# A change to a kernel

A Trainium2 kernel in raw Bass. Each change is traced through the code before it is run; then its result is given, and at the end why.

## The inputs

From the reference program:

~~~python
D_MODEL = 1024
BATCH = 1
SEQ = 1024
DEPTH = 1
PLE_DIM = 256
HG_WIDTH = D_MODEL // 2
HG_KDIM = 128
HG_HEADS = HG_WIDTH // HG_KDIM
HG_VDIM = HG_WIDTH // HG_HEADS
HG_CHUNK = 64
FOX_WIDTH = D_MODEL // 2
FOX_HDIM = 64
FOX_HEADS = FOX_WIDTH // FOX_HDIM
FOX_BLOCK = 128
D_FF = 4 * D_MODEL
N_IN = 4 * HG_WIDTH + 3 * FOX_WIDTH + FOX_HEADS + 2 * D_MODEL
LN_EPS = 1e-5
RMS_EPS = 1e-6
DEEPNORM_ALPHA = (2.0 * DEPTH) ** 0.25
DEEPNORM_BETA = (8.0 * DEPTH) ** -0.25
kernel_name = "hybrid_hgrn2_fox_deepnorm_block"
_drawn_inputs = setup_inputs
def setup_inputs(seed: int = 0) -> dict:
    key = jax.random.key(seed)
    ks = jax.random.split(key, 20)
    f32 = jnp.float32
    nrm = lambda k, shape, s: jax.random.normal(k, shape, f32) * s
    beta = DEEPNORM_BETA
    return {
        "x": nrm(ks[0], (BATCH, SEQ, D_MODEL), 1.0),
        "p": nrm(ks[1], (DEPTH, BATCH, SEQ, PLE_DIM), 1.0),
        "ln0_g": 1.0 + nrm(ks[2], (D_MODEL,), 0.02),
        "ln0_b": nrm(ks[3], (D_MODEL,), 0.02),
        "w_in": nrm(ks[4], (DEPTH, D_MODEL, N_IN), D_MODEL ** -0.5),
        "hg_lb": nrm(ks[5], (DEPTH + 1, HG_WIDTH), 1.0),
        "hg_norm_g": 1.0 + nrm(ks[6], (DEPTH, HG_WIDTH), 0.02),
        "fox_fb": jnp.linspace(1.0, 4.0, FOX_HEADS, dtype=f32)[None, :] + nrm(ks[7], (DEPTH, FOX_HEADS), 0.1),
        "w_a": nrm(ks[8], (DEPTH, HG_WIDTH, D_MODEL), beta * HG_WIDTH ** -0.5),
        "w_b": nrm(ks[9], (DEPTH, FOX_WIDTH, D_MODEL), beta * FOX_WIDTH ** -0.5),
        "w_o": nrm(ks[10], (DEPTH, D_MODEL, D_MODEL), beta * D_MODEL ** -0.5),
        "ln1_g": 1.0 + nrm(ks[11], (DEPTH, D_MODEL), 0.02),
        "ln1_b": nrm(ks[12], (DEPTH, D_MODEL), 0.02),
        "w_ff1": nrm(ks[13], (DEPTH, D_MODEL, D_FF), beta * D_MODEL ** -0.5),
        "w_ff2": nrm(ks[14], (DEPTH, D_FF, D_MODEL), beta * D_FF ** -0.5),
        "w_pg": nrm(ks[15], (DEPTH, D_MODEL, D_MODEL), D_MODEL ** -0.5),
        "w_p": nrm(ks[16], (DEPTH, PLE_DIM, D_MODEL), beta * PLE_DIM ** -0.5),
        "ln2_g": 1.0 + nrm(ks[17], (DEPTH, D_MODEL), 0.02),
        "ln2_b": nrm(ks[18], (DEPTH, D_MODEL), 0.02),
    }
def setup_inputs(seed=0):
    import zlib
    import numpy as np
    out = dict(_drawn_inputs(seed))
    spreads = {}
    factors = {'ln0_g': 2.819,
     'ln0_b': 2.917,
     'hg_lb': 6.58,
     'hg_norm_g': 30.343,
     'ln1_g': 7.846,
     'ln1_b': 8.111,
     'ln2_g': 23.703,
     'ln2_b': 23.957,
     'fox_fb': 2.685,
     'w_pg': 3.901}
    for name, (base, spread) in spreads.items():
        noise = np.random.default_rng([zlib.crc32(name.encode()), seed]).standard_normal(out[name].shape)
        drawn = base * np.exp(spread * noise) if base else spread * noise
        out[name] = __import__('jax').numpy.asarray(drawn.astype(out[name].dtype))
    for name, factor in factors.items():
        out[name] = (out[name] * factor).astype(out[name].dtype)
    return out
~~~

## The kernel

This version passes the check below. Parts that the changes do not touch are left out, as marked.

~~~python
from contextlib import ExitStack
import numpy as np
import concourse.bass as bass
from concourse import mybir
F32 = mybir.dt.float32
F32R = mybir.dt.float32r
BF16 = mybir.dt.bfloat16
U8 = mybir.dt.uint8
ALU = mybir.AluOpType
ACT = mybir.ActivationFunctionType
P = 128
S = 1024
D = 1024
KD = D // P
TT = S // P
HALF = 512
HG = 512
NHG = 4
FX = 512
NFX = 8
NPAIR = 4
# ... lines 22 to 29 left out
C_FQ, C_FK, C_FV, C_FF = 2048, 2560, 3072, 3584
C_GA, C_GB = 3592, 4616
CHUNKS = []
def _plan():
    add = CHUNKS.append
# ... lines 35 to 40 left out
        add(("in", C_HQ + 128 * (n + 1)))
        add(("in", C_HF + 128 * (n + 1)))
# ... lines 43 to 56 stand in the diff
    for m in range(8):
        add(("ab", 128 * m))
    for _ in range(2):
# ... lines 60 to 65 left out
C_VFX = 20
# ... lines 67 to 72 left out
SPARE = 2
WHI, WLO = 3, 7
XHI, XLO = 11, 19
PG_X, PG_G0, PG_B0 = 27, 38, 39
# ... lines 77 to 85 stand in the diff
PG_MIX = 11
PG_R, PG_G1, PG_B1, PG_PTH, PG_PTL, PG_PRAW = (19, 20, 51), 21, 22, 23, 25, 19
# ... lines 88 to 90 left out
EARLY_SLOT = [(10, 4), (8, 5), (10, 4), (10, 4)]
# ... lines 92 to 95 left out
SLOT = {1: 11, 2: 12, 5: 8, 6: 5, 3: 9, 7: 21, 4: 22}
# ... lines 97 to 102 left out
FW_SLOT = [(0, 1), (2, 3), (11, 12), (8, 5), (9, 21), (22, 19)]
PG_RS = 31
# ... lines 105 to 111 stand in the diff
    LAST_IN[_c] = max([b for b in range(_c) if PARTS[b] == PARTS[_c]], default=None)
HI_BY_ACT = range(C_O + 4, C_O + 16)
HG_LEAD = 12
NPG, NPAIRS = 4, 20
# ... lines 116 to 123 left out
AT = {e: n for n, e in enumerate(SEQ)}
DONE = {e: 2 * NPG + n + 1 for n, e in enumerate(SEQ)}
# ... lines 126 to 161 left out
def block_kernel(nc, x, p, ln0_g, ln0_b, w_in, hg_lb, hg_norm_g, fox_fb, w_a, w_b, w_o, ln1_g, ln1_b,
                 w_ff1, w_ff2, w_pg, w_p, ln2_g, ln2_b, c_ident, c_causal, c_masks,
                 h_scratch, c_scratch, pw_scratch, acc_scratch, act_scratch, out):
    with ExitStack() as ctx:
        sb = lambda name, shape, dt: ctx.enter_context(nc.sbuf_tensor(name, shape, dt))
        sem = lambda name: ctx.enter_context(nc.semaphore(name))
# ... lines 168 to 179 left out
        def F(page, off=0, n=1024):
            t, at = f32_pages[page + off // 1024]
            return t[:, at + off % 1024:at + off % 1024 + n]
        def R(page, off=0, n=1024):
            t, at = f32r_pages[page]
            return t[:, at + off:at + off + n]
        ident = sb("ident", [P, P], F32)
# ... lines 187 to 203 left out
        nmx = sb("nmx", [P, 2, 1], F32)
        psm = sb("psm", [P, 4, 1], F32)
        rinv = sb("rinv", [P, 2, 1], F32)
        dense = [ctx.enter_context(nc.psum_tensor(f"dense{i}", [P, 2 * HALF], F32)) for i in range(2)]
        mixA = ctx.enter_context(nc.psum_tensor("mixA", [P, 2 * HALF], F32))
        mixB = ctx.enter_context(nc.psum_tensor("mixB", [P, 2 * HALF], F32))
# ... lines 210 to 217 left out
        w_hi, w_hi_act, w_split = sem("w_hi"), sem("w_hi_act"), sem("w_split")
        mm_done = sem("mm_done")
# ... lines 220 to 223 left out
        v_ready = sem("v_ready")
# ... lines 225 to 227 left out
        eb_exp, qe_ready = sem("eb_exp"), sem("qe_ready")
        kd_sub, kd_exp, kd_ready, kt_turned, kt_done = (
            sem("kd_sub"), sem("kd_exp"), sem("kd_ready"), sem("kt_turned"), sem("kt_done"))
# ... lines 231 to 234 left out
        fq_ready, fk_ready = sem("fq_ready"), sem("fk_ready")
        c_lin, c_abs, c_log, c_ready, c_stored = (
            sem("c_lin"), sem("c_abs"), sem("c_log"), sem("c_ready"), sem("c_stored"))
        negc_in = [sem("negc_in0"), sem("negc_in1")]
        qk_done, x_ready, nmx_ready, p_ready, p_turned, pt_done, pv_done, o_ready = (
# ... lines 240 to 246 stand in the diff
        mix_ready = sem("mix_ready")
        pe_in, pe_turned, pe_hi, pe_split = sem("pe_in"), sem("pe_turned"), sem("pe_hi"), sem("pe_split")
# ... lines 249 to 269 left out
        fw_in, acc_in, AFTER_X = x_in[0:6], x_in[6:8], 16
        early_in, fr_in, AFTER_W0, AFTER_EARLY = w0_landed, w0_landed, 32, 64
# ... lines 272 to 277 stand in the diff
            SET.append((1 - SET[-1] if SET else 0) if on is None else on)
            BANK.append(0)
            earlier = [j for j in range(len(FREED)) if SET[j] == SET[-1]]
            BEFORE.append(earlier[-1] if earlier else None)
            for c in range(chunk - 3, chunk + 1) if name[0] in ("vhg", "vfx") else (chunk,):
                USED_BY[c] = len(FREED)
            FREED.append(freed)
            CHUNK_OF.append(chunk)
        for t in range(TT):
            job(("vhg", t), C_VHG + 3, (v_ready, t + 1))
        job(("f", 0), 4, (f_exp, 1))
        job(("q", 0), 5, (q_ready, 1))
        for n in range(NHG):
            c = 6 + 3 * n
            job(("g", n), c, (gate_ready, n + 1))
            if n < NHG - 1:
                job(("q", n + 1), c + 1, (q_ready, n + 2))
# ... lines 295 to 308 stand in the diff
            job(("B", m), C_AB + m, (b_used, m + 1))
        for h in range(2):
            for m in range(KD):
                job(("mix", h, m), C_O + 8 * h + m, (mix_ready, 8 * h + m + 1))
        for m in range(KD):
            job(("pw", m), C_PW + m // 4, (pw_ready, m + 1))
# ... lines 315 to 321 stand in the diff
        w_views = {"in": kview(w_in), "o": kview(w_o), "pg": kview(w_pg), "p": kview(w_p),
                   "ff1": kview(w_ff1), "ff2": kview(w_ff2), "a": kview(w_a), "b": kview(w_b)}
# ... lines 324 to 329 stand in the diff
            v = F(page, off, HALF).rearrange("q (a n) -> q a n", n=2 * m)
            return v[:, :, 0:m], v[:, :, m:2 * m], v[:, :, m - 1:m]
# ... lines 332 to 340 left out
        def x_part(i, k, lo):
# ... lines 342 to 347 left out
        def slot_half(q, i, lo, view_=None):
# ... lines 349 to 365 left out
        def _(sp):
            def load_chunk(c):
                kind, at = CHUNKS[c][0], CHUNKS[c][-1]
# ... lines 369 to 378 left out
                for dst, s in zip(k4, src):
                    if len(s.shape) == 3:
                        dst = dst.rearrange("q (k n) -> q k n", k=s.shape[1])
                    sp.dma_start(dst, s).then_inc(landed, 16)
            def load_negc(hh):
                if hh >= 2:
                    sp.wait_ge(x_ready, 8 * (hh - 1))
                sp.dma_start(F(PG_NEGC[hh % 2]), row(c_scratch[hh, :])).then_inc(negc_in[hh % 2], 16)
            sp.dma_start(F(PG_X), x_t[0]).then_inc(x_in[0], 16)
            for c in range(C_END):
# ... lines 389 to 392 left out
                if c == 5:
                    sp.dma_start(F(PG_T3, 0, P), c_causal).then_inc(consts_in, 16)
                    sp.dma_start(F(PG_T2), c_masks.rearrange("q a n -> q (a n)")).then_inc(consts_in, 16)
                    with nc.allow_non_contiguous_dma(reason="a few hundred words, once"):
# ... lines 397 to 399 left out
                        sp.dma_start(fb[0:NFX, :], fox_fb.rearrange("a h -> h a")).then_inc(cols_in, 16)
                if c == 25:
                    sp.wait_ge(c_ready, 1)
                    sp.dma_start(c_scratch[:, :], F(PG_CROW)[0:NFX, :]).then_inc(c_stored, 16)
# ... lines 404 to 411 stand in the diff
                                 p.rearrange("l a (t q) d -> q (l a t) d", q=P)).then_inc(pe_in, 16)
                    sp.dma_start(F(PG_G1), row(ln1_g[0, :])).then_inc(rows1_in, 16)
# ... lines 414 to 428 left out
            def load_pair(q):
                w, at = (w_views["pg"], 256 * q) if q < NPG else (w_views["ff1"], 256 * (q - NPG))
# ... lines 431 to 435 left out
                for i in range(2):
                    sp.dma_start(as4(F(PG_RW[q % 2] + i)), w[:, 4 * i:4 * i + 4, at:at + 256]).then_inc(rw_in[q % 2], 16)
# ... lines 438 to 448 left out
            def block_of(h, d, m, k):
                at = 256 * d + P * (m - 1)
# ... lines 451 to 510 left out
            last = NPAIRS - 1
# ... lines 512 to 549 left out
        def _(pool):
            for j in (2, 3):
# ... lines 552 to 559 stand in the diff
                elif LAST_IN[c] is not None:
                    pool.wait_ge(mm_done, USED_BY[LAST_IN[c]] + 1)
                elif c == 19:
                    pool.wait_ge(kt_turned, 2 * NHG)
                    pool.wait_ge(y_done, 2 * (NHG - 1))
                elif c == 24:
                    pool.wait_ge(o_done, 2 * NHG)
                if c not in HI_BY_ACT:
                    nc.gpsimd.tensor_copy(R(hi), F(RAW + c % 2)).then_inc(w_hi, 1)
                    pool.wait_ge(w_hi, c - 3 if c < HI_BY_ACT[0] else c - 3 - len(HI_BY_ACT))
                for at in (0, HALF):
                    ins = nc.gpsimd.tensor_tensor(R(lo, at, HALF), F(RAW + c % 2, at, HALF),
                                                  R(hi, at, HALF).bitcast(F32), ALU.subtract)
                ins.then_inc(w_split, 1)
            PT = nc.gpsimd.tensor_tensor
            for t in range(4, TT - 1):
                tt = slice((t - 4) * P, (t - 3) * P)
                pool.wait_ge(t_sum, 3 * (t - 4) + 2)
                PT(tr_all[:, 12:16, tt], x_raw[:, 4:8, tt], tr_all[:, 4:8, tt], ALU.subtract).then_inc(t4_sum, 1)
                for k in range(0, 16, 4):
                    pool.wait_ge(t_hi, t - 3 if t < 6 else 2 + k // 4 + 1)
                    PT(t_lo_all[:, k:k + 4, tt], tr_all[:, k:k + 4, tt], t_hi_all[:, k:k + 4, tt].bitcast(F32),
                       ALU.subtract).then_inc(t_split, 1)
# ... lines 583 to 591 left out
            def weight_sum(q, i):
                pool.wait_ge(rw_in[q % 2], 32 * (q // 2 + 1))
                slot_free(q, i)
                raw = lambda j: as4(F(SLOT[j], HALF, HALF))
# ... lines 596 to 631 left out
            for n, r in enumerate(BY_ACT):
                o = F(PG_OUT + r % 4)
                pool.wait_ge(ln2_z, n + 1)
                for at in (0, HALF):
                    cols = slice(at, at + HALF)
# ... lines 637 to 639 left out
                for at in (0, HALF):
                    cols = slice(at, at + HALF)
# ... lines 642 to 644 left out
        def _(pe):
            mm = nc.tensor.matmul
# ... lines 647 to 665 left out
            def feature_job(name, col, stride, acts_hi, acts_lo, ready=None, cut=halves):
                j = JOB[name]
                begin(j)
                hi, lo = PARTS[CHUNK_OF[j]]
# ... lines 670 to 672 left out
                for k in range(K):
                    if ready is not None:
                        pe.wait_ge(ready[0], ready[1](k))
                    at = col + k * stride
# ... lines 677 to 699 left out
            for t in range(TT + 1):
                if t < TT:
                    dst = (mixA, mixB)[t % 2]
# ... lines 703 to 714 left out
            def hg_step(n, i):
# ... lines 716 to 742 left out
                elif i < 20:
# ... lines 744 to 746 left out
                    pe.wait_ge(v_ready, TT)
# ... lines 748 to 751 left out
                elif i < 22:
                    hf = i - 20
                    pe.wait_ge(st_ready, 2 * n + hf + 1)
                    pe.wait_ge(qe_ready, n + 1)
                    pe.wait_ge(pred_done, 16 * n + 16)
                    for c in range(4 * hf, 4 * hf + 4):
                        o = bankM[2 + hf][:, (c % 4) * P:(c % 4 + 1) * P]
                        ins = mm(o, vtile(PG_VHG, c)[:, n * P:(n + 1) * P], F(PG_S, c * P, P),
                                 start=True, stop=c == 0)
                        if c:
                            ins = mm(o, F(PG_ST, c * P, P), F(PG_T1, c * P, P), start=False, stop=True)
                    ins.then_inc(o_done, 1)
                else:
                    hf = i - 22
                    pe.wait_ge(sq_done, 2 * n + hf + 1)
                    mm(bankM[hf], mean_w[:, :], F(PG_T3, hf * HALF, HALF), start=True,
                       stop=True).then_inc(rms_done, 1)
            def dense_stream(names):
# ... lines 770 to 776 stand in the diff
                    hg_step(*divmod(step - HG_LEAD, 24))
            for _ in stream:
                pass
# ... lines 780 to 841 stand in the diff
                for name, hi, lo, first in (("A", PG_YAH, PG_YAL, 0), ("B", PG_YBH, PG_YBL, 4)):
                    for _ in feature_job((name, m), first * P, P, [R(hi + k) for k in range(4)],
                                         [R(lo + k) for k in range(4)],
                                         (y_split, lambda k: first + k + 1) if m == 0 else None):
# ... lines 846 to 852 stand in the diff
                                                  F(PG_PRAW + t // 4, (t % 4) * PLE + k * P, P), ident[:, :])
                    ins.then_inc(pe_turned, 1)
            def turn_mix(t):
# ... lines 856 to 860 left out
                for k in range(KD):
                    ins = nc.tensor.transpose(mixA[:, k * P:(k + 1) * P], F(PG_MIX + k, t * P, P), ident[:, :])
# ... lines 863 to 892 left out
            def seven(o, page, i):
                for k in range(4):
                    hi, lo = R(page, k * P, P), R(page, HALF + k * P, P)
# ... lines 896 to 946 left out
            def down(w, cols):
# ... lines 948 to 957 left out
                for j in range(8):
# ... lines 959 to 965 left out
                    hi, lo = R(slot[0], j * P, P), R(slot[1], j * P, P)
# ... lines 967 to 991 left out
        def _(act):
            A = nc.scalar.activation
# ... lines 994 to 1011 left out
            def store_values(page, name, t, count):
                done(act, name, t)
                nc.scalar.copy(vtile(page, t), out_of(name, t)[:, 0:HG]).then_inc(v_ready, 1)
# ... lines 1015 to 1028 left out
            def neg_exp(page, sem_, *name):
                done(act, *name)
                A(F(page), out_of(*name)[:, :], ACT.Exp, scale=-1.0).then_inc(sem_, 1)
# ... lines 1032 to 1053 left out
            def scaled_copy(page, sem_, scale, *name):
                done(act, *name)
                nc.scalar.mul(F(page), out_of(*name)[:, :], scale).then_inc(sem_, 1)
            act.wait_ge(lb_mx, 1)
            A(lbt[:, 2:4, :], lbt[:, 0:2, :], ACT.Exp).then_inc(lb_exp, 1)
# ... lines 1059 to 1071 left out
            for n in range(NHG):
                nxt = n + 1
                q_page, b_page = PG_HQ + nxt % 2, PG_HB + nxt % 2
                for hl in range(14):
                    act.wait_ge(ab_sub, 14 * n + hl + 1)
                    ab = F(PG_AB + (hl % 4) // 2, (hl % 2) * HALF, HALF)
                    A(ab, ab, ACT.Exp).then_inc(ab_exp, 1)
                    if hl < 2:
                        act.wait_ge(kt_turned, 2 * n + hl + 1)
                        nc.scalar.copy(F(PG_KT, hl * HALF, HALF), bankM[hl]).then_inc(kt_done, 1)
                    elif hl == 2:
# ... lines 1083 to 1089 stand in the diff
                        sig_exp(q_page, "q", nxt)
                    elif hl == 5:
# ... lines 1092 to 1105 left out
                else:
                    scaled_copy(PG_FK, fk_ready, 1.0, "fk", 0)
                for hf in range(2):
                    act.wait_ge(o_done, 2 * n + hf + 1)
                    A(F(PG_T3, hf * HALF, HALF), bankM[2 + hf], ACT.Square).then_inc(sq_done, 1)
                if nxt < NHG:
# ... lines 1112 to 1115 left out
                for hf in range(2):
                    t3 = F(PG_T3, hf * HALF, HALF)
                    act.wait_ge(rms_done, 2 * n + hf + 1)
                    own_step(A(t3, bankM[hf], ACT.Ln, bias=eps[:, 1:2]))
# ... lines 1120 to 1161 stand in the diff
            for i in range(3, 15):
                sigmoid(G_PAGES[i], gx_exp, "gx", i)
            done(act, "gx", 15)
# ... lines 1165 to 1172 stand in the diff
            nc.scalar.preload_act_table_set("natural_log_exp_and_others")
            def pe_parts():
                for k in range(2):
                    act.wait_ge(pe_turned, k + 1)
                    nc.scalar.copy(R(PG_PTH + k), (mixA, mixB)[k][:, :]).then_inc(pe_hi, 1)
            def h1_high(t):
                cols = slice(t * P, (t + 1) * P)
                mixed = mixB[:, :].rearrange("q (k n) -> q k n", k=KD)
                act.wait_ge(h1_turned, t + 1)
                nc.scalar.copy(x_raw[:, :, cols], mixed).then_inc(h1_raw, 1)
                if t < 4:
                    nc.scalar.copy(b_hi[:, :, cols], mixed).then_inc(h1_hi, 1)
                else:
                    act.wait_ge(h1_raw, t + 1)
                    nc.scalar.copy(b22_hi_all[:, :, (t - 4) * P:(t - 3) * P], x_raw[:, 4:8, cols]).then_inc(b22_hi, 1)
            def t_high(t):
# ... lines 1189 to 1191 left out
                nc.scalar.copy(t_hi_all[:, :, tt], tr_all[:, :, tt]).then_inc(t_hi, 1)
            for h in range(2):
                for m in range(KD):
                    done(act, "mix", h, m)
                    nc.scalar.copy(F(PG_MIX + m, h * HALF, HALF),
                                   out_of("mix", h, m)[:, 0:HALF]).then_inc(mix_ready, 1)
                    c = C_O + 8 * h + m + 4
                    if c in HI_BY_ACT:
                        act.wait_ge(w_landed[c % 2], 32 * (c // 2 - 1))
                        nc.scalar.copy(R(PARTS[c][0]), F(RAW + c % 2)).then_inc(w_hi_act, 1)
# ... lines 1202 to 1272 left out
            for t in (6, 7):
                for n in range(4):
# ... lines 1275 to 1278 left out
                    cols = slice((t - 4) * P, (t - 3) * P)
# ... lines 1280 to 1310 left out
            last = NPAIRS - 1
# ... lines 1312 to 1360 left out
            for r in range(TT):
# ... lines 1362 to 1367 left out
                A(F(PG_OUT + r % 4), dense[r % 2][:, :], ACT.Identity, scale=rstd[:, r % 2, 2:3],
                  bias=rstd[:, r % 2, 1:2]).then_inc(ln2_z, 1)
        @block.vector
        def _(dve):
# ... lines 1372 to 1401 left out
            def low_part(lo_all, hi_all, src, t):
                cols = slice(t * P, (t + 1) * P)
# ... lines 1404 to 1468 left out
            def level_sub(n, hl):
                m, hf = 64 >> (hl // 2), hl % 2
                early, late, mid = level_views(PG_HB + n % 2, hf * HALF, m)
                to_early, to_late, _ = level_views(PG_AB + (hl % 4) // 2, (hl % 2) * HALF, m)
# ... lines 1473 to 1477 left out
            def level_mul(n, hl):
                m, hf = 64 >> (hl // 2), hl % 2
                early, late, _ = level_views(PG_AB + (hl % 4) // 2, (hl % 2) * HALF, m)
# ... lines 1481 to 1491 left out
            def states(n, u):
                dve.wait_ge(upd_done, 2 * n + u + 1)
                last = min(4 * u + 4, TT - 1) - 1
# ... lines 1495 to 1516 left out
            for n in range(NHG):
                for i in range(19):
# ... lines 1519 to 1526 left out
                    if i == 5:
                        dve.wait_ge(eb_exp, n + 1)
                        V.tensor_tensor(F(PG_T1), F(PG_T1), F(PG_HQ + n % 2), ALU.mult).then_inc(qe_ready, 1)
# ... lines 1530 to 1537 left out
                if n < NHG - 1:
# ... lines 1539 to 1542 left out
            z, tmp = F(PG_CROW)[0:NFX, :], F(PG_XP)[0:NFX, :]
            done(dve, "crow")
            V.tensor_scalar(z, out_of("crow")[0:NFX, :], fb[0:NFX, :], None, ALU.add).then_inc(c_lin, 1)
            dve.wait_ge(c_lin, 1)
            V.scalar_tensor_tensor(out=tmp, in0=z, scalar=-1.0, in1=z, op0=ALU.mult, op1=ALU.max).then_inc(c_abs, 1)
            dve.wait_ge(c_log, 1)
            then(V.scalar_tensor_tensor(out=z, in0=z, scalar=0.0, in1=tmp, op0=ALU.min, op1=ALU.subtract))
# ... lines 1550 to 1556 stand in the diff
                    if G % 8 == 0:
                        dve.wait_ge(negc_in[hh % 2], 16 * (hh // 2 + 1))
                    if G == 0:
                        dve.wait_ge(c_ready, 1)
                    if G >= 2:
                        dve.wait_ge(p_turned, G - 1)
                    V.tensor_tensor_reduce(out=F(PG_XP + G % 2, 0, L), in0=mixA[:, 0:L],
                                           in1=F(PG_NEGC[hh % 2], 0, L), scale=1.0, scalar=-3.0e38,
                                           op0=ALU.add, op1=ALU.max,
# ... lines 1566 to 1585 stand in the diff
            for m in range(KD + 1):
                if m < KD:
# ... lines 1588 to 1590 left out
                    done(dve, "A", m)
                    V.tensor_tensor(t1, out_of("A", m)[:, :], F(PG_GA[m]), ALU.mult).then_inc(a_used, 1)
                    done(dve, "B", m)
                    V.tensor_tensor(t2, out_of("B", m)[:, :], F(PG_GB[m]), ALU.mult).then_inc(b_used, 1)
                    dve.wait_ge(b_used, m + 1)
                    V.tensor_tensor(t1, t1, t2, ALU.add).then_inc(m_sum, 1)
                if m >= 1:
                    i = m - 1
                    dve.wait_ge(y_hi, 8 + i + 1)
                    V.tensor_tensor(R(PG_GB[i]), F(PG_M1 + 2 * (i % 2)), R(PG_GA[i]).bitcast(F32),
                                    ALU.subtract).then_inc(m_split, 1)
            for k in range(2):
                dve.wait_ge(pe_hi, k + 1)
                V.tensor_tensor(R(PG_PTL + k), (mixA, mixB)[k][:, :], R(PG_PTH + k).bitcast(F32),
                                ALU.subtract).then_inc(pe_split, 1)
            def h1_low(t):
                mixed = mixB[:, :].rearrange("q (k n) -> q k n", k=KD)
                cols = slice(t * P, (t + 1) * P)
                dve.wait_ge(h1_hi, t + 1)
                V.tensor_tensor(b_lo[:, :, cols], mixed, b_hi[:, :, cols].bitcast(F32), ALU.subtract).then_inc(h1_split, 1)
            def token_sums(t):
                mixed = mixB[:, :].rearrange("q (k n) -> q k n", k=KD)
                cols, tt = slice(t * P, (t + 1) * P), slice((t - 4) * P, (t - 3) * P)
# ... lines 1614 to 1634 left out
            def early_low(e, i):
                hi, lo = R(EARLY_SLOT[e][i - 1], 0, HALF), R(EARLY_SLOT[e][i - 1], HALF, HALF)
# ... lines 1637 to 1677 left out
            def add_up(q, c):
                m, cols = 2 * q + c // 10 - 1, slice((c % 10 - 1) * HALF, (c % 10) * HALF)
# ... lines 1680 to 1699 left out
            def fw_low(w):
                h, i, d = FW[w]
                hi, lo = FW_SLOT[w % 6]
# ... lines 1703 to 1710 left out
            for n, (q, i) in enumerate(SEQ):
                if q < NPG:
                    dve.wait_ge(early_out, 2 * NPG)
                    p1, u5, u2 = half(PG_P1E, q), half(PG_U, 1), half(PG_U, 0)
                    dst = lambda c: pg_half(q, c)
                else:
                    p1, u5, u2 = half(PG_P1, q % 2), half(PG_U5, q % 2), half(PG_U2, q % 2)
                    dst = lambda c: sq_half(q, c)
# ... lines 1719 to 1836 left out
            def last_add(half_, d):
                n = LAST4 + 4 * half_ + d
                cols = slice(half_ * 256, half_ * 256 + 256)
# ... lines 1840 to 1905 left out
~~~

## The check

Each version is built for the chip and then run in the instruction-level simulator with its race detector on. The run must end, and the outputs must be finite and agree with the reference within bounds. A version can fail by a data race, a semaphore race, a deadlock, NaN or inf, wrong values, a read of memory that it has not written, or a refusal by the build. The simulator fills memory that was never written with NaN and refuses most reads of bytes that still belong to an earlier tile. The race detector takes semaphore waits and drains, with what follows from them, as order. Queue order serves between TensorE's matmuls and transposes, except in the row-tile case below; on another engine it does not order a compute instruction's write after an earlier compute instruction's read, whatever the distance. It also counts as data races, when nothing orders them, two engines on one PSUM bank and 32-partition quadrant, reads included; two matmuls from different row tiles of one tiling mode into one bank and quadrant; and two Pool instructions in which different Q7 cores both read or both write the same 16 partitions, the cores being counted from each operand's start partition. A wait on an engine's compute instruction covers its earlier compute instructions. Most reads of SBUF or PSUM bytes last written under another tensor's name are refused, padding included.

## Change 1, to the kernel above

~~~diff
--- before.py
+++ after.py
@@ -43,14 +43,15 @@
     add(("in", C_HGATE + 384))
     add(("in", C_FQ))
     add(("in", C_FK))
-    add(("in", C_GA))
+    add(("in", C_FQ + 128))
     add(("in", C_FF))
     for j in range(4):
         add(("in", C_FV + 128 * j))
     for n in range(1, 4):
-        add(("in", C_FQ + 128 * n))
         add(("in", C_FK + 128 * n))
-    for m in range(1, 8):
+        if n < 3:
+            add(("in", C_FQ + 128 * (n + 1)))
+    for m in range(8):
         add(("in", C_GA + 128 * m))
     for m in range(8):
         add(("in", C_GB + 128 * m))
@@ -77,9 +78,11 @@
 PG_HQ, PG_HB, PG_HK, PG_GATE = 27, 29, 31, (33, SPARE)
 PG_AB, PG_S, PG_KT, PG_ST, PG_T1, PG_T2, PG_T3 = 34, 36, 37, 38, 39, 40, 41
 PG_VHG, PG_YA = 42, 46
-PG_FQ, PG_FK, PG_CROW, PG_NEGC = 27, 29, 32, (33, 41)
-PG_VFX, PG_XP, PG_PT, PG_O, PG_YB = 34, 38, (40, 32), SPARE, 42
-PG_GA = [31, 27, 29, 32, 28, 30, 33, 34]
+PG_FQ, PG_FK, PG_CROW, PG_NEGC = (27, 31), 29, 32, (SPARE, 41)
+PG_VS, PG_XP, PG_YB = (28, 30, 34, 35, 36, 37, 40, 32), 38, (44, 45, 42, 43)
+PG_QS, PG_KS, PG_KL = (50, 51), (52, 53), 33
+PG_PTH2, PG_PTL2 = 5, 9
+PG_GA = [27, 29, 31, 28, 30, 32, 33, 34]
 PG_GB = [35, 36, 37, 38, 39, 40, 41, SPARE]
 PG_YAH, PG_YAL, PG_YBH, PG_YBL = 11, 15, 19, 23
 PG_M1, PG_M2 = 46, 47
@@ -105,7 +108,8 @@
 FX_HI, FX_LO = (43, 27), (47, 35)
 PG_G2, PG_B2, PG_OUT = 13, 14, 15
 PG_W0 = 42
-BESIDE = {4: (46, 47), 5: (48, 49), 19: (33, 40), 24: (42, 43), 25: (44, 45)}
+BESIDE = {4: (46, 47), 5: (48, 49), 19: (33, 40), 24: (42, 43),
+          26: (3, 7), 27: (4, 8), 30: (3, 7), 31: (4, 8)}
 PARTS, LAST_IN = {}, {}
 for _c in range(len(CHUNKS)):
     PARTS[_c] = BESIDE.get(_c, (WHI + _c % 4, WLO + _c % 4))
@@ -240,7 +244,7 @@
             sem("qk_done"), sem("x_ready"), sem("nmx_ready"), sem("p_ready"), sem("p_turned"), sem("pt_done"),
             sem("pv_done"), sem("o_ready"))
         rinv_ready = sem("rinv_ready")
-        ot_done, yb_done = sem("ot_done"), sem("yb_done")
+        pt_split, o_moved = sem("pt_split"), sem("o_moved")
         gx_exp, gx_ready = sem("gx_exp"), sem("gx_ready")
         y_hi, y_split = sem("y_hi"), sem("y_split")
         a_used, b_used, m_sum, m_split = sem("a_used"), sem("b_used"), sem("m_sum"), sem("m_split")
@@ -272,6 +276,7 @@
         fx_in, AFTER_NEGC = negc_in, 64
         rows2_in, AFTER_ROWS = rows_in, 32
         out_stored, AFTER_PW = pw_stored + pw_in, 64
+        qk_hi, qk_lo, v_split, p_scaled = kd_sub, kd_exp, eb_exp, qe_ready
         JOB, FREED, CHUNK_OF, USED_BY, SET, BANK, BEFORE = {}, [], [], {}, [], [], []
         def job(name, chunk, freed, on=None):
             JOB[name] = len(FREED)
@@ -295,14 +300,15 @@
                 job(("f", n + 1), c + 2, (f_exp, n + 2))
         job(("fq", 0), 16, (fq_ready, 1))
         job(("fk", 0), 17, (fk_ready, 1))
-        job(("gx", 0), 18, (gx_exp, 1))
+        job(("fq", 1), 18, (fq_ready, 2))
         job(("crow",), 19, (c_lin, 1))
         for t in range(TT):
-            job(("vfx", t), C_VFX + 3, (v_ready, TT + t + 1))
+            job(("vfx", t), C_VFX + 3, (v_split, NHG + t + 1))
         for n in range(1, NPAIR):
-            job(("fq", n), 22 + 2 * n, (fq_ready, n + 1), on=0)
-            job(("fk", n), 23 + 2 * n, (fk_ready, n + 1), on=0)
-        for i in range(1, 16):
+            job(("fk", n), 22 + 2 * n, (fk_ready, n + 1), on=0)
+            if n + 1 < NPAIR:
+                job(("fq", n + 1), 23 + 2 * n, (fq_ready, n + 2), on=0)
+        for i in range(16):
             job(("gx", i), 29 + i, (gx_exp, i + 1), on=0 if i <= 3 else None)
         for m in range(KD):
             job(("A", m), C_AB + m, (a_used, m + 1))
@@ -315,7 +321,7 @@
         def out_of(*name):
             return dense[SET[JOB[name]]]
         def o_bank(G):
-            return dense[1][:, (G % 2) * HALF:(G % 2) * HALF + 64]
+            return dense[1][:, (G % 2) * HALF:(G % 2) * HALF + 2 * P]
         def done(eng, *name):
             eng.wait_ge(mm_done, JOB[name] + 1)
         kview = lambda w: w.rearrange("a (k p) n -> p (a k) n", p=P)
@@ -324,6 +330,15 @@
         ff2_rows = w_ff2.rearrange("a (j k p) n -> p k (a j) n", k=2, p=P)
         x_t = x.rearrange("a (t p) d -> (a t) p d", p=P)
         out_t = out.rearrange("a (t p) d -> (a t) p d", p=P)
+        def qk_rows(e):
+            return slice(64 * e, 64 * e + 64), slice(64 - 64 * e, 128 - 64 * e)
+        def v_part(t, lo, view_):
+            v = view_(PG_VS[t]).rearrange("q (n c f) -> q n c f", n=NPAIR, c=4)
+            return v[:, :, 1:3, :] if lo else v[:, :, 0::3, :]
+        def pt_part(G, lo):
+            i = G % 8
+            v = R(PG_PTL2 if lo else PG_PTH2, 0, 2048).rearrange("q (j n) -> q j n", n=2 * P)
+            return v[:, 0:i + 1, (i % 2) * P:(i % 2) * P + P]
         def vtile(page, t):
             return F(page + t // 2, (t % 2) * HG, HG)
         def level_views(page, off, m):
@@ -404,8 +419,8 @@
                     sp.wait_ge(c_stored, 16)
                     load_negc(0)
                     load_negc(1)
-                if 29 <= c < 35:
-                    load_negc(c - 27)
+                if 28 <= c < 34:
+                    load_negc(c - 26)
                 if c == C_O + 4:
                     done(sp, "B", KD - 1)
                     sp.dma_start(F(PG_PRAW, 0, 2048).rearrange("q (t d) -> q t d", d=PLE),
@@ -552,8 +567,29 @@
                 pool.wait_ge(w0_hi, j + 1)
                 nc.gpsimd.tensor_tensor(R(WLO + j), F(PG_W0 + j), R(WHI + j).bitcast(F32),
                                         ALU.subtract).then_inc(w0_split, 1)
+            def split_head(hh, done_):
+                n, e = hh // 2, hh % 2
+                own, other = qk_rows(e)
+                pool.wait_ge(qk_hi, NHG + 3 * hh + 3)
+                if hh == 0:
+                    pool.wait_ge(mm_done, JOB["crow",] + 1)
+                pool.wait_ge(w_split, done_)
+                for k, (dst, raw, hi) in enumerate((
+                        (R(PG_QS[e])[other, :], F(PG_FQ[n % 2])[own, :], R(PG_QS[e])[own, :]),
+                        (R(PG_KL)[own, :], F(PG_FK)[own, :], R(PG_KS[e])[own, :]))):
+                    if k:
+                        pool.wait_ge(qk_lo, NHG + 2 * hh + 1)
+                    for at in (0, HALF):
+                        cols = slice(at, at + HALF)
+                        ins = nc.gpsimd.tensor_tensor(dst[:, cols], raw[:, cols], hi[:, cols].bitcast(F32), ALU.subtract)
+                    ins.then_inc(qk_lo, 1)
+                pool.wait_ge(qk_lo, NHG + 2 * hh + 2)
             for c in range(4, C_END):
                 hi, lo = PARTS[c]
+                for hh in {25: (0, 1), 27: (2, 3), 28: (4,), 29: (5,), 30: (6,), 31: (7,)}.get(c, ()):
+                    split_head(hh, c - 4)
+                if c == 34:
+                    pool.wait_ge(pv_done, 8 * NPAIR)
                 pool.wait_ge(w_landed[c % 2], 32 * (c // 2 - 1))
                 if c in HI_BY_ACT:
                     pool.wait_ge(w_hi_act, HI_BY_ACT.index(c) + 1)
@@ -770,7 +806,7 @@
                 for name in names:
                     yield from std(name)
             stream = dense_stream([("g", 0), ("q", 1), ("f", 1), ("g", 1), ("q", 2), ("f", 2), ("g", 2),
-                                   ("q", 3), ("f", 3), ("g", 3), ("fq", 0), ("fk", 0), ("gx", 0), ("crow",)])
+                                   ("q", 3), ("f", 3), ("g", 3), ("fq", 0), ("fk", 0), ("fq", 1), ("crow",)])
             for step in range(HG_LEAD + 24 * NHG):
                 next(stream)
                 if step >= HG_LEAD:
@@ -780,62 +816,54 @@
             for t in range(TT):
                 value_job("vfx", t)
             def scores(G):
-                n, e, i = G // 16, (G // 8) % 2, G % 8
-                lo = 64 * e
-                pe.wait_ge(fk_ready, n + 1)
-                pe.wait_ge(fq_ready, n + 1)
+                hh, i = G // 8, G % 8
+                e = hh % 2
+                own = qk_rows(e)[0]
+                pe.wait_ge(qk_hi, NHG + 3 * hh + 3)
+                pe.wait_ge(qk_lo, NHG + 2 * hh + 2)
                 if G:
                     pe.wait_ge(x_ready, G)
                 else:
                     pe.wait_ge(y_done, 2 * NHG)
-                if G >= 18:
-                    pe.wait_ge(yb_done, (G - 18) // 16 + 1)
-                q = F(PG_FQ + n % 2, i * P, P)[lo:lo + 64, :]
-                k = F(PG_FK + n % 2)[lo:lo + 64, :]
                 L = (i + 1) * P
-                if L > HALF:
-                    mm(mixA[:, 0:HALF], q, k[:, 0:HALF], start=True, stop=True)
-                at = HALF if L > HALF else 0
-                mm(mixA[:, at:L], q, k[:, at:L], start=True, stop=False)
+                for at in range(0, L, HALF):
+                    cols = slice(at, max(at + 2 * P, min(L, at + HALF)))
+                    last = L <= at + HALF
+                    mm(mixA[:, cols], R(PG_QS[e], i * P, P), R(PG_KS[e])[:, cols], start=True, stop=False)
+                    mm(mixA[:, cols], R(PG_QS[e], i * P, P)[own, :], R(PG_KL)[own, cols], start=False, stop=not last)
                 mm(mixA[:, L - P:L], identb[:, :], causal[:, :], start=False, stop=True,
                    ).then_inc(qk_done, 1)
             def turn_probs(G):
                 i = G % 8
-                pe.wait_ge(p_ready, G + 1)
+                pe.wait_ge(p_scaled, NHG + G + 1)
                 if G:
-                    pe.wait_ge(pt_done, G)
+                    pe.wait_ge(pt_split, G)
                 for j in range(i + 1):
                     ins = nc.tensor.transpose(mixB[:, j * P:(j + 1) * P], F(PG_XP + G % 2, j * P, P), ident[:, :])
                 ins.then_inc(p_turned, 1)
-            def weigh_values(G):
-                i, hh = G % 8, G // 8
-                pe.wait_ge(pt_done, G + 1)
-                if G >= 2:
-                    pe.wait_ge(o_ready, G - 1)
-                for j in range(i + 1):
-                    ins = mm(o_bank(G), F(PG_PT[G % 2], j * P, P),
-                             vtile(PG_VFX, j)[:, 64 * hh:64 * hh + 64], start=j == 0, stop=j == i)
+            def weigh_values(m):
+                hh, last = m // 4, 2 * (m % 4) + 1
+                pe.wait_ge(pt_split, 2 * m + 2)
+                if m >= 2:
+                    pe.wait_ge(o_ready, m - 1)
+                for j in range(last + 1):
+                    v = R(PG_VS[j], hh * P, P)
+                    mm(o_bank(m), v, R(PG_PTH2 + j // 4, (j % 4) * 2 * P, 2 * P), start=j == 0, stop=False)
+                    ins = mm(o_bank(m), v, R(PG_PTL2 + j // 4, (j % 4) * 2 * P, 2 * P), start=False, stop=j == last)
                 ins.then_inc(pv_done, 1)
-            def turn_outputs(n):
-                pe.wait_ge(o_ready, 16 * (n + 1))
-                pe.wait_ge(x_ready, min(16 * (n + 1) + 2, 64))
-                for i in range(TT):
-                    ins = nc.tensor.transpose(mixA[:, i * P:(i + 1) * P], F(PG_O, i * P, P), ident[:, :])
-                ins.then_inc(ot_done, 1)
-            pe.wait_ge(v_ready, 2 * TT)
-            stream = dense_stream([(x, n) for n in range(1, NPAIR) for x in ("fq", "fk")]
-                                  + [("gx", i) for i in range(1, 16)])
-            next(stream)
+            pe.wait_ge(v_split, NHG + TT)
+            stream = dense_stream([("fk", 1), ("fq", 2), ("fk", 2), ("fq", 3), ("fk", 3)] + [("gx", i) for i in range(16)])
             for G in range(16 * NPAIR + 3):
-                if G >= 18 and (G - 18) % 16 == 0:
-                    turn_outputs((G - 18) // 16)
+                if G >= 4 and G % 2 == 0:
+                    weigh_values((G - 4) // 2)
+                if 2 <= G < 66:
+                    turn_probs(G - 2)
                 if G < 64:
                     scores(G)
-                if 1 <= G < 65:
-                    turn_probs(G - 1)
-                if 2 <= G < 66:
-                    weigh_values(G - 2)
                 next(stream)
+            for _ in range(5):
+                next(stream)
+            pe.wait_ge(o_ready, 8 * NPAIR)
             for _ in stream:
                 pass
             for m in range(KD):
@@ -846,7 +874,7 @@
                         pass
             def turn_embeddings():
                 pe.wait_ge(pe_in, 16)
-                pe.wait_ge(yb_done, NPAIR)
+                pe.wait_ge(pt_split, 16 * NPAIR)
                 for k in range(2):
                     for t in range(TT):
                         ins = nc.tensor.transpose((mixA, mixB)[k][:, t * P:(t + 1) * P],
@@ -1083,7 +1111,7 @@
                         eb_part(n)
                     elif n == NHG - 1:
                         if hl == 8:
-                            scaled_copy(PG_FQ, fq_ready, 0.125, "fq", 0)
+                            scaled_copy(PG_FQ[0], fq_ready, 0.125, "fq", 0)
                     elif hl == 4:
                         if n:
                             act.wait_ge(y_done, 2 * n)
@@ -1120,42 +1148,73 @@
                     A(t3, t3, ACT.Exp, scale=-0.5).then_inc(rs_ready, 1)
                 if nxt < NHG:
                     sig_end(PG_GATE[nxt % 2], g_exp)
-            neg_exp(PG_GA[0], gx_exp, "gx", 0)
+            scaled_copy(PG_FQ[1], fq_ready, 0.125, "fq", 1)
+            def head_high(hh, k):
+                n, e = hh // 2, hh % 2
+                own, other = qk_rows(e)
+                act.wait_ge(fq_ready, n + 1)
+                act.wait_ge(fk_ready, n + 1)
+                if hh >= 2:
+                    act.wait_ge(qk_done, 8 * (hh - 1))
+                raw = F(PG_FK)[own, :] if k else F(PG_FQ[n % 2])[own, :]
+                dst = R(PG_QS[e])[own, :] if k == 0 else R(PG_KS[e])[own if k == 1 else other, :]
+                nc.scalar.copy(dst, raw).then_inc(qk_hi, 1)
+            for k in range(3):
+                head_high(0, k)
             tmp = F(PG_XP)[0:NFX, :]
             act.wait_ge(c_abs, 1)
             own_step(A(tmp, tmp, ACT.Exp, scale=-1.0))
             A(tmp, tmp, ACT.Ln, bias=1.0).then_inc(c_log, 1)
             for t in range(TT):
-                store_values(PG_VFX, "vfx", t, 8)
+                done(act, "vfx", t)
+                if t == TT - 1:
+                    act.wait_ge(c_stored, 16)
+                nc.scalar.copy(v_part(t, False, R), out_of("vfx", t)[:, 0:HG].rearrange(
+                    "q (n c f) -> q n c f", n=NPAIR, c=2)).then_inc(v_ready, 1)
+                if t < 3:
+                    head_high(1, t)
+            def stream_out(k):
+                if k >= 5:
+                    act.wait_ge(qk_lo, NHG + 2 * (6 if k == 5 else 8))
+                    neg_exp(G_PAGES[k - 5], gx_exp, "gx", k - 5)
+                elif k % 2 == 0:
+                    n = k // 2 + 1
+                    act.wait_ge(qk_lo, NHG + 4 * n)
+                    scaled_copy(PG_FK, fk_ready, 1.0, "fk", n)
+                else:
+                    n = k // 2 + 2
+                    act.wait_ge(qk_lo, NHG + 4 * (n - 1))
+                    scaled_copy(PG_FQ[n % 2], fq_ready, 0.125, "fq", n)
             G_PAGES = PG_GA + PG_GB
-            act.wait_ge(c_stored, 16)
-            for G in range(16 * NPAIR + 3):
-                if G % 8 == 7 and G < 64:
-                    k = G // 8
-                    n = k // 2 + 1
-                    if k >= 6:
-                        neg_exp(G_PAGES[k - 5], gx_exp, "gx", k - 5)
-                    elif k % 2 == 0:
-                        scaled_copy(PG_FQ + n % 2, fq_ready, 0.125, "fq", n)
-                    else:
-                        scaled_copy(PG_FK + n % 2, fk_ready, 1.0, "fk", n)
-                if G >= 18 and (G - 18) % 16 == 0:
-                    n = (G - 18) // 16
-                    act.wait_ge(ot_done, n + 1)
-                    nc.scalar.copy(F(PG_YB + n), mixA[:, :]).then_inc(yb_done, 1)
-                if G < 64:
-                    L = (G % 8 + 1) * P
-                    act.wait_ge(nmx_ready, G + 1)
-                    x_ = F(PG_XP + G % 2, 0, L)
-                    if G >= 4:
-                        act.wait_ge(rinv_ready, G - 3)
-                    A(x_, x_, ACT.Exp, bias=nmx[:, G % 2, :], accum_out=psm[:, G % 4, :]).then_inc(p_ready, 1)
+            for G in range(16 * NPAIR + 4):
                 if 1 <= G < 65:
-                    L = ((G - 1) % 8 + 1) * P
-                    act.wait_ge(p_turned, G)
-                    if G >= 3:
-                        act.wait_ge(pv_done, G - 2)
-                    nc.scalar.copy(F(PG_PT[(G - 1) % 2], 0, L), mixB[:, 0:L]).then_inc(pt_done, 1)
+                    g = G - 1
+                    act.wait_ge(nmx_ready, g + 1)
+                    x_ = F(PG_XP + g % 2, 0, (g % 8 + 1) * P)
+                    if g >= 4:
+                        act.wait_ge(rinv_ready, g - 3)
+                    A(x_, x_, ACT.Exp, bias=nmx[:, g % 2, :], accum_out=psm[:, g % 4, :]).then_inc(p_ready, 1)
+                if G and G % 8 == 0 and G <= 64:
+                    stream_out(G // 8 - 1)
+                if 2 <= G < 66:
+                    g = G - 2
+                    act.wait_ge(p_turned, g + 1)
+                    if g >= 2:
+                        act.wait_ge(pv_done, g // 2)
+                    nc.scalar.copy(pt_part(g, False), mixB[:, 0:(g % 8 + 1) * P].rearrange("q (j n) -> q j n", n=P),
+                                   ).then_inc(pt_done, 1)
+                if 1 <= G < 65:
+                    g = G - 1
+                    x_ = F(PG_XP + g % 2, 0, (g % 8 + 1) * P)
+                    act.wait_ge(rinv_ready, g + 1)
+                    A(x_, x_, ACT.Identity, scale=rinv[:, g % 2, :]).then_inc(p_scaled, 1)
+                if G >= 4 and G % 2 == 0:
+                    m = (G - 4) // 2
+                    own, other = qk_rows(m // 4 % 2)
+                    act.wait_ge(pv_done, m + 1)
+                    nc.scalar.copy(F(PG_YB[m // 8], (m % 4) * 2 * P, 2 * P)[own, :], o_bank(m)[other, :]).then_inc(o_moved, 1)
+                if G >= 8 and G % 8 < 3 and G // 8 + 1 < NFX:
+                    head_high(G // 8 + 1, G % 8)
             for i in range(3):
                 sig_log(G_PAGES[i])
                 sig_end(G_PAGES[i], gx_ready)
@@ -1165,8 +1224,9 @@
             for k in range(4):
                 nc.scalar.copy(R(PG_YAH + k), F(PG_YA + k)).then_inc(y_hi, 1)
             sigmoid(G_PAGES[15], gx_exp, "gx", 15)
+            act.wait_ge(o_ready, 8 * NPAIR)
             for k in range(4):
-                nc.scalar.copy(R(PG_YBH + k), F(PG_YB + k)).then_inc(y_hi, 1)
+                nc.scalar.copy(R(PG_YBH + k), F(PG_YB[k])).then_inc(y_hi, 1)
             for m in range(KD):
                 act.wait_ge(m_sum, m + 1)
                 nc.scalar.copy(R(PG_GA[m]), F(PG_M1 + 2 * (m % 2))).then_inc(y_hi, 1)
@@ -1550,7 +1610,28 @@
             then(V.memset(tmp, 1.0))
             then(V.tensor_tensor_scan(tmp, tmp, z, 0.0, ALU.mult, ALU.add))
             V.tensor_scalar(z, tmp, -1.0, None, ALU.mult).then_inc(c_ready, 1)
-            for G in range(16 * NPAIR + 2):
+            for t in range(TT):
+                dve.wait_ge(v_ready, TT + t + 1)
+                V.tensor_tensor(v_part(t, True, R), out_of("vfx", t)[:, 0:HG].rearrange("q (n c f) -> q n c f", n=NPAIR, c=2),
+                                v_part(t, False, R).bitcast(F32), ALU.subtract).then_inc(v_split, 1)
+            blocks = R(PG_PTH2, 0, 6 * 1024).rearrange("q (j n) -> q j n", n=2 * P)
+            for G in range(16 * NPAIR + 4):
+                if 1 <= G < 65:
+                    g = G - 1
+                    dve.wait_ge(p_ready, g + 1)
+                    if g >= 2:
+                        dve.wait_ge(p_scaled, NHG + g - 1)
+                    V.reciprocal(rinv[:, g % 2, :], psm[:, g % 4, :]).then_inc(rinv_ready, 1)
+                if 2 <= G < 66:
+                    g = G - 2
+                    L = (g % 8 + 1) * P
+                    if g >= 2:
+                        dve.wait_ge(pv_done, g // 2)
+                    if g % 2 == 0:
+                        V.memset(blocks[:, g % 8 + 1::16, 0:P], 0.0)
+                    dve.wait_ge(pt_done, g + 1)
+                    V.tensor_tensor(pt_part(g, True), mixB[:, 0:L].rearrange("q (j n) -> q j n", n=P),
+                                    pt_part(g, False).bitcast(F32), ALU.subtract).then_inc(pt_split, 1)
                 if G < 64:
                     hh, L = G // 8, (G % 8 + 1) * P
                     dve.wait_ge(qk_done, G + 1)
@@ -1566,20 +1647,16 @@
                                            accum_out=mx[:, G % 2, :]).then_inc(x_ready, 1)
                     dve.wait_ge(x_ready, G + 1)
                     V.tensor_scalar(nmx[:, G % 2, :], mx[:, G % 2, :], -1.0, None, ALU.mult).then_inc(nmx_ready, 1)
-                if G >= 2:
-                    g, n, e, i = G - 2, (G - 2) // 16, ((G - 2) // 8) % 2, (G - 2) % 8
-                    dve.wait_ge(p_ready, g + 1)
-                    V.reciprocal(rinv[:, g % 2, :], psm[:, g % 4, :]).then_inc(rinv_ready, 1)
-                    dve.wait_ge(rinv_ready, g + 1)
-                    dve.wait_ge(pv_done, g + 1)
-                    if g % 16 == 0 and n:
-                        dve.wait_ge(ot_done, n)
-                    V.tensor_scalar(F(PG_O, i * P + 64 * e, 64), o_bank(g), rinv[:, g % 2, :], None,
-                                    ALU.mult).then_inc(o_ready, 1)
+                if G >= 5 and G % 2 == 1:
+                    m = (G - 5) // 2
+                    own = qk_rows(m // 4 % 2)[0]
+                    yb = F(PG_YB[m // 8], (m % 4) * 2 * P, 2 * P)[own, :]
+                    dve.wait_ge(o_moved, m + 1)
+                    V.tensor_tensor(yb, o_bank(m)[own, :], yb, ALU.add).then_inc(o_ready, 1)
             for k in range(8):
                 dve.wait_ge(y_hi, k + 1)
                 src, hi, lo = ((F(PG_YA + k), PG_YAH + k, PG_YAL + k) if k < 4
-                               else (F(PG_YB + k - 4), PG_YBH + k - 4, PG_YBL + k - 4))
+                               else (F(PG_YB[k - 4]), PG_YBH + k - 4, PG_YBL + k - 4))
                 V.tensor_tensor(R(lo), src, R(hi).bitcast(F32), ALU.subtract).then_inc(y_split, 1)
             dve.wait_ge(gx_ready, 3)
             dve.wait_ge(gx_exp, 16)
~~~

### Trace

1. Hunks in order.
 - Chunk plan: 18 becomes fq1, 24..28 become fk1, fq2, fk2, fq3, fk3, and 29..36 the eight GA chunks.
 - Pages: FQ (27,31), FK 29, NEGC (2,41), V on eight pages, YB (44,45,42,43), QS 50/51, KS 52/53, KL 33, split PT at 5,6 and 9,10.
 - BESIDE: 25 goes; 26, 27, 30, 31 move to (3,7)/(4,8).
 - Semaphores: `pt_split`, `o_moved` are new; `qk_hi, qk_lo, v_split, p_scaled` alias `kd_sub, kd_exp, eb_exp, qe_ready`.
 - Jobs and `o_bank` (256 columns).
 - Helpers `qk_rows`, `v_part`, `pt_part`.
 - SP: negc loads at c 28..33.
 - Pool: `split_head` and a wait at c == 34.
 - PE: scores, turns and weighing; output turns go.
 - ACT: `head_high`, `stream_out`, new loop.
 - DVE: V low parts, memsets, PT low parts, output add.

2. Chunk counts. 24 + 5 = 29, then GA 29..36, so GB still starts at 37. `22 + 2 * n` gives 24, 26, 28 for fk1..3 and `23 + 2 * n` gives 25, 27 for fq2, fq3. The stream list has the same order as the jobs. fq2 frees at `fq_ready` 3, the third increment.

3. Aliased semaphores. Can an old wait be met by a new increment? `eb_exp` is waited to `n + 1` by DVE, which itself makes the `v_split` increments later. PE waits `qe_ready` to 4 before `o_done`, and ACT makes `p_scaled` increments only after `o_done` 8. The `kd_sub` and `kd_exp` lines are left out; if each has four increments, the base NHG fits, and kd waits precede `kt_turned`, which ACT waited on.

4. Weight slots. LAST_IN[25]=21, [26]=20, [27]=25, [28]=26, [29]=27, [30]=28, [31]=29, [32]=30, [33]=31. All avoid pages 5,6,9,10. Chunk 34 returns to (5,9), held by `pool.wait_ge(pv_done, 8 * NPAIR)`. The PE loop consumes only through gx3 (chunk 32) before that count, so no cycle arises. First use of pages 5..10 for PT: DVE waited `v_ready` 16, so chunks 22 and 23 are finished with.

5. Head splitting. `head_high(2,k)` runs at ACT G=8,9,10, after `stream_out(0)` wrote fk1. It waits `qk_done` 8, so head 0's matmuls have finished, and those waited on `qk_lo`, covering Pool's reads. Overwrites of FK: `act.wait_ge(qk_lo, NHG + 4 * n)` means 8 for fk1 (heads 0, 1), 12 for fk2 (heads 0..3), 16 for fk3 (heads 0..5). Each Pool split waited on `qk_hi`, so ACT's own earlier reads are also covered. FQ[0] gets fq2 after heads 0, 1; FQ[1] gets fq3 after heads 0..3. gx0 on page 27 waits for six heads, gx1 on 29 for eight.

6. Q7 cores. Pool writes `R(PG_QS[e])[other, :]` at start partition 64 for e=0 while reading at 0. Different cores then touch the same 16 partitions as neighbouring full-width instructions. `pool.wait_ge(w_split, done_)` with c-4 is chunk c-1's count. `qk_lo` waits stand between k=0 and k=1 and after the head. These are completion waits. Both inputs start on `own`.

7. KL page 33 held chunk 19; head 0 waits `mm_done` for crow. Page 40 takes vfx 6 after crow too. Page 32 holds CROW until `act.wait_ge(c_stored, 16)` before vfx 7; `c_ready` precedes DVE's low-part loop, and SP's c=25 does not depend on vfx, so the chain moves. Page 2 takes negc 0 after `c_ready`, which covers earlier DVE reads of the gate page.

8. Algebra. Q stack is hi on own and lo on other, against Khi twice; the own-row matmul adds Qhi·Klo. For L=128 columns 0:256 are written, within K's 1024. For L=640 the trips are 0:512 with stop, then 512:768 followed by the causal product. V: even head has [hi,lo] in c 0,1, odd head [lo,hi] in c 2,3; ACT moves `other` into `own` and DVE adds `own`. For m=31: head 7, YB[3], columns 768:1024.

9. PT blocks. g=0: memset at 1 and 17, columns 0:128; 17 is PTL2's block 1, because 4096/256=16. g=6: 7 and 23. The zero half covers the even query tile's missing key tile. g=2's ACT write reaches block 1 after `pv_done` 1, and PE waited `pt_split` 2, which covers the memset. g=8 waits `pv_done` 4, so head 0 has been consumed.

10. Cycle check at G=16. PE weigh(6) needs `pt_split` 14, given at DVE G=15; turn(14) needs `p_scaled` for g=14, given at ACT G=15; scores(16) needs `x_ready` 16, head 2 high (ACT G=10) and low (Pool c=27, before the head 3 wait). The next job waits for `stream_out(1)` at ACT G=16, which needs only nmx 16 first. Pool's head 3 wait resolves at ACT G=18; chunk 27 is wanted at PE G=24. Negc 3 at SP c=29 can wait for chunk 27's split, still before DVE G=24. Negc 7: chunk 31's split needs head 7 highs (ACT G=50), before 56. Last trips: PE G=66 weighs m=31, ACT G=66 moves it, DVE G=67 adds it.

11. PSUM. mixB: ACT copies, DVE waits `pt_done`, PE waits `pt_split`. `o_bank`: DVE waits `o_moved`, PE waits `o_ready` two back. Neighbouring m use different banks. After 67+5 nexts, at eight per job, nine jobs end at gx3; gx4 on dense[1] comes after `o_ready` 32. The embedding turns wait `pt_split` 64, which also covers DVE's last mixA read.

12. Small tiles. `rinv` is rewritten after `p_scaled` NHG+g-1, `psm` after `rinv_ready` g-3, `nmx` after `p_ready` G. The in-place Identity waits `rinv_ready`, which DVE gave after `p_ready`, so ACT's own read after write is covered. XP is rewritten after `p_turned` G-1. Pages 28.. for gates come after ACT's `pv_done` 32.

13. The page tables, early users of pages 50..53, and whether pages 5..10 lie in one tensor are in left-out lines; nothing printed contradicts them.

14. No printed line leads to a fault. The riskiest new access is the PT memset and half-block rewrite, closed by `pv_done` g//2 together with PE's `pt_split` 2m+2. The forecast is a pass, with the unseen page map as the remaining risk.

Verdict before the run: it passes the check (chance of passing: 77 in 100).

### Result

The version was refused by the build.

~~~text
AssertionError: memset: ap has dtype dt.float32r, which MEMSET cannot write (the compiler back end fails NEFF generation with NCC_IXCG864, an ISA check); memset a float32 bitcast of the access pattern instead, ap.bitcast(dt.float32), which fills it with the constant's float32 bits (a float32r matmul truncates the low 12 mantissa bits of whatever the tile holds)
  line 1980, in kernel: block_kernel(nc, *args)
  line 1430, in block_kernel: @block.vector
  line 1631, in _: V.memset(blocks[:, g % 8 + 1::16, 0:P], 0.0)
~~~

## Trying a fix

The build refuses `V.memset(blocks[:, g % 8 + 1::16, 0:P], 0.0)`, because the access pattern has dtype float32r and MEMSET cannot write it. `blocks` is made from `R(PG_PTH2, 0, 6 * 1024)`, so the slice keeps float32r. At G = 2, g = 0, the first memset addresses blocks 1 and 17, as step 9 works out; that step checks places and order, not the dtype. The change added both lines. A repair has to write the same zero bytes to the same tensor, since `weigh_values` reads them through `R`, and can do so through a float32 view. Bitcasting the memset's operand does this and leaves addresses and waits alone; zero has no low mantissa bits to lose. No other printed memset has a float32r operand: `V.memset(tmp, 1.0)` takes its page from `F`.

~~~diff
--- before.py
+++ after.py
@@ -1629,5 +1629,5 @@
                         dve.wait_ge(pv_done, g // 2)
                     if g % 2 == 0:
-                        V.memset(blocks[:, g % 8 + 1::16, 0:P], 0.0)
+                        V.memset(blocks[:, g % 8 + 1::16, 0:P].bitcast(F32), 0.0)
                     dve.wait_ge(pt_done, g + 1)
                     V.tensor_tensor(pt_part(g, True), mixB[:, 0:L].rearrange("q (j n) -> q j n", n=P),
~~~

The memset now has a float32 operand over the same two half blocks, so the dtype refusal goes. The bitcast follows a form that `pt_part(g, False).bitcast(F32)` already uses on a strided view. No count, page or wait moves. What remains is what the refusal hid: the build stopped before any simulation, so the page map, the split heads and the aliased semaphores are still untested. A pass is likelier than not. Chance of passing: 79 in 100.

The patched version passed the check.

The run confirms that the build accepts the bitcast and that the simulator, race detector and value comparison pass with split heads, aliased semaphores and new pages as written; the patched version was not run on a chip. The patch cures the fault for the check: the same half blocks receive the same zero bits. It adds no wait and gives up no overlap and no part of the change. No printed line shows another place to mend.

## Why change 1 failed

The rule that decides the case comes from the message: MEMSET cannot write float32r, and a float32 bitcast of the access pattern is a legal form. Slicing and `rearrange` keep the dtype that `R` gives, so the first memset traced already breaks the rule, whatever `pv_done` or the block indices say.

Before the change, the only memset printed in the DVE's code was `V.memset(tmp, 1.0)`, on an `F` view. Float32r pages were written there by `tensor_tensor`, which the message does not concern.

On a chip. The build refuses this version, so no program exists and nothing reaches a chip.

The trace in hindsight. Step 9 visited the line and stopped too early. Its blocks 1 and 17 for g = 0, and 7 and 23 for g = 6, recount correctly, and so does the order against `pt_split` and `pv_done`. It did not ask whether a memset may write the view's dtype. Step 14 named this memset as the riskiest new access, but closed it by order alone; its sentence that no printed line leads to a fault is false.

The clue was printed: `blocks` is built with `R`, and the memset beneath it carries no `bitcast(F32)`. Checking the operands of each added instruction would have put that dtype beside the opcode, although the refusal itself is known from the message. The slot list of step 4 and the nine jobs of step 11 recount correctly, and the patched version passed with the order of step 9 unchanged.

To carry over. When a change adds a memset on a view made for float32r matmul operands, check the view's dtype against what MEMSET can write, as well as the indices and the order; by the message, a float32 bitcast serves instead.
